# A change to a kernel

A Trainium2 kernel in Tile for eight cores. Each change is traced through the code before it is run; then its result is given, and at the end why.

## The inputs

From the reference program:

~~~python
D_MODEL = 1024
BATCH = 1
SEQ = 512
DEPTH = 2
GRID_W = 64
CTX_LEN = 256
D_MIX = D_MODEL
D_FOURIER = D_MIX // 2
FOURIER_GROUPS = 8
FOURIER_GW = D_FOURIER // FOURIER_GROUPS
D_MLSTM = D_MIX - D_FOURIER
MLSTM_HEADS = 4
MLSTM_HD = D_MLSTM // MLSTM_HEADS
N_GATE = 4 * MLSTM_HEADS
D_IN = D_FOURIER + 2 * D_MLSTM + N_GATE
CONV_K = 3
CHUNK = 128
D_FF = 2816
N_MOD = 9
FFN_RES = 0.5
EPS = 1e-6
kernel_name = "hybrid_fourier_mlstm_macaron_dit"
_drawn_inputs = setup_float32
def setup_float32(seed: int = 0) -> dict:
    key = jax.random.key(0)
    ks = jax.random.split(key, 20)
    nrm = lambda k, shape, s: jax.random.normal(k, shape, jnp.float32) * s
    forget_bias = jnp.linspace(3.0, 6.0, MLSTM_HEADS, dtype=jnp.float32)
    gb = nrm(ks[14], (DEPTH, 4, MLSTM_HEADS), 0.1)
    gb = gb + jnp.stack([jnp.zeros_like(forget_bias), forget_bias,
                         jnp.zeros_like(forget_bias), forget_bias])[None]
    return {
        "x": nrm(ks[0], (BATCH, SEQ, D_MODEL), 1.0),
        "c": nrm(ks[1], (BATCH, D_MODEL), 1.0),
        "ctx": nrm(ks[2], (BATCH, CTX_LEN, D_MODEL), 1.0),
        "c_ctx": nrm(ks[3], (D_MODEL,), 1.0),
        "w_ada": nrm(ks[4], (DEPTH, D_MODEL, N_MOD * D_MODEL), 0.5 * D_MODEL ** -0.5),
        "b_ada": nrm(ks[5], (DEPTH, N_MOD * D_MODEL), 0.02),
        "norm_w": 1.0 + nrm(ks[6], (DEPTH, 6, D_MODEL), 0.05),
        "w_ff_in": nrm(ks[7], (DEPTH, 2, D_MODEL, 2 * D_FF), D_MODEL ** -0.5),
        "w_ff_out": nrm(ks[8], (DEPTH, 2, D_FF, D_MODEL), D_FF ** -0.5),
        "w_in": nrm(ks[9], (DEPTH, D_MODEL, D_IN), D_MODEL ** -0.5),
        "w_fmix": nrm(ks[10], (DEPTH, FOURIER_GROUPS, FOURIER_GW, FOURIER_GW), FOURIER_GW ** -0.5),
        "conv_w": nrm(ks[11], (DEPTH, CONV_K, CONV_K, D_MLSTM), (CONV_K * CONV_K) ** -0.5),
        "conv_b": nrm(ks[12], (DEPTH, D_MLSTM), 0.02),
        "w_qkv": nrm(ks[13], (DEPTH, 3, MLSTM_HEADS, MLSTM_HD, MLSTM_HD), MLSTM_HD ** -0.5),
        "gate_b": gb,
        "mlstm_norm_w": 1.0 + nrm(ks[15], (DEPTH, D_MLSTM), 0.05),
        "w_out": nrm(ks[16], (DEPTH, D_MIX, D_MODEL), D_MIX ** -0.5),
    }
def setup_float32(seed=0):
    import zlib
    import numpy as np
    out = dict(_drawn_inputs(seed))
    spreads = {}
    factors = {'conv_b': 3.072, 'mlstm_norm_w': 4.469}
    for name, (base, spread) in spreads.items():
        noise = np.random.default_rng([zlib.crc32(name.encode()), seed]).standard_normal(out[name].shape)
        drawn = base * np.exp(spread * noise) if base else spread * noise
        out[name] = __import__('jax').numpy.asarray(drawn.astype(out[name].dtype))
    for name, factor in factors.items():
        out[name] = (out[name] * factor).astype(out[name].dtype)
    return out
def setup_inputs():
    return {k: jnp.asarray(v).astype(jnp.bfloat16) for k, v in setup_float32(0).items()}
~~~

## The kernel

This version passes the check below. Parts that the changes do not touch are left out, as marked.

~~~python
import numpy as np
import ml_dtypes
import concourse.bass as bass
from concourse import mybir
BF = mybir.dt.bfloat16
F32 = mybir.dt.float32
I32 = mybir.dt.int32
A = mybir.AluOpType
AF = mybir.ActivationFunctionType
GROUPS = [list(range(8))]
DBG = None
def input_shard_spec():
    four = ("core_a", "core_b")
    eight = ("core_a", "core_b", "hbm")
    return {
        "w_ff_out": (None, None, eight, None),
        "conv_w": (None, None, None, four),
        "conv_b": (None, four),
        "w_qkv": (None, None, four, None, None),
        "gate_b": (None, None, four),
        "w_fmix": (None, eight, None, None),
    }
def _bf(x):
    return np.ascontiguousarray(np.asarray(x, dtype=np.float32)).astype(ml_dtypes.bfloat16)
def _f32(x):
    return np.ascontiguousarray(np.asarray(x, dtype=np.float32))
def _tables():
    t = {}
# ... lines 29 to 59 left out
            ab[pid, 64 + g * 4 + pid // 2, 128 + g] = 1.0
            ab[pid, 96 + g * 4 + pid // 2, 128 + g] = 1.0
    t["abt"] = _bf(ab)
    selj = np.zeros((16, 8, 128))
    for R in range(8):
        for s in range(2):
            par, q = R // 4, R % 4
            selj[R * 2 + s, par * 2 + s, q * 32:(q + 1) * 32] = 1.0
            q, half = R // 2, R % 2
            selj[R * 2 + s, 4 + half * 2 + s, q * 32:(q + 1) * 32] = 1.0
    t["selj"] = _bf(selj)
    selq = np.zeros((4, 128))
    for q in range(4):
        selq[q, q * 32:(q + 1) * 32] = 1.0
    t["selq"] = _bf(selq)
    return t
MAGIC = 0x5F3759DF + 1
HID = [(0, 128), (128, 128), (256, 96)]
NEG = -3.0e38
class _Ev:
    def __init__(self):
        self.t = None
class _Driver:
    def __init__(self):
        self.now = 0.0
        self.tasks = []
        self.n = 0
    def add(self, prio, gen, at=None):
        self.n += 1
        self.tasks.append([prio, self.n, self.now if at is None else at, gen, None])
    def set(self, ev, lat=0.0):
        ev.t = self.now + lat
    def run(self):
        while self.tasks:
            best, soon = None, None
            for t in self.tasks:
                if t[4] is not None:
                    if t[4].t is None:
                        continue
                    t[2] = max(t[2], t[4].t)
                    t[4] = None
                if t[2] <= self.now:
                    if best is None or (t[0], t[1]) < (best[0], best[1]):
                        best = t
                elif soon is None or t[2] < soon:
                    soon = t[2]
            if best is None:
                assert soon is not None, "stuck"
                self.now = soon
                continue
            try:
                r = next(best[3])
            except StopIteration:
                self.tasks.remove(best)
                continue
            if isinstance(r, _Ev):
                best[4] = r
                continue
            pe, lat = r[0], r[1]
            if len(r) > 2:
                best[0] = r[2]
            self.now += pe
            best[2] = self.now + lat
def kernel(tc, ins, outs):
    nc = tc.nc
    from contextlib import ExitStack
    with ExitStack() as ctx:
        ET = mybir.EngineType
        ctx.enter_context(tc.manual_schedule(engines={ET.PE, ET.SP, ET.Pool}))
        _body(tc, nc, ins, outs, ctx)
def _body(tc, nc, ins, outs, ctx):
    one = ctx.enter_context(tc.sbuf_pool(name="one", bufs=1))
    two = ctx.enter_context(tc.sbuf_pool(name="two", bufs=2))
    thr = ctx.enter_context(tc.sbuf_pool(name="thr", bufs=3))
    pbig = ctx.enter_context(tc.psum_pool(name="pbig", bufs=4))
    pms = ctx.enter_context(tc.psum_pool(name="pms", bufs=4))
    V, S, T, G = nc.vector, nc.scalar, nc.tensor, nc.gpsimd
    out = outs[0]
    pid = nc.sync.partition_id()
    tabs = _tables()
    D = _Driver()
# ... lines 141 to 143 left out
        def matmul(*a, **k):
            last_pe[0] = T.matmul(*a, **k)
        @staticmethod
        def transpose(*a, **k):
            last_pe[0] = T.transpose(*a, **k)
    P = PE
    def dump(name, ap, dtype=BF):
        if DBG is None:
            return
        d = nc.dram_tensor("dbg_" + name, list(ap.shape), dtype)
        nc.sync.dma_start(out=d[tuple(slice(None) for _ in ap.shape)], in_=ap)
        DBG.append(name)
    def big():
        return pbig.tile([128, 512], F32, name="big", tag="big")
    def ms():
        return pms.tile([128, 512], F32, name="ms", tag="ms")
    gated = [False]
    def load(o, i):
        d = nc.sync.dma_start(out=o, in_=i)
        if gated[0] and last_pe[0] is not None:
            tc.add_manual_dep(d.ins if hasattr(d, "ins") and not isinstance(d.ins, list) else d, iname(last_pe[0]),
                              mybir.DependencyInfo(mybir.DependencyClass.Sync, mybir.DependencyReason.DATA),
                              reason="pace")
        return d
    def iname(i):
        return i.name if hasattr(i, "name") else i.ins.name
    def table(name, shape, src=None, dtype=BF):
        t = nc.inline_tensor(tabs[name], name="tab_" + name)
        tl = one.tile(shape, dtype, name=name)
        ap = t[tuple(slice(None) for _ in tabs[name].shape)]
        load(tl[:], src(ap) if src else ap)
        return tl
    K = {}
    EV = {}
    def ev(*key):
        if key not in EV:
            EV[key] = _Ev()
        return EV[key]
    wada = {}
    W1, W2, MIXW = {}, {}, {}
    bada = {}
    def piece():
        return one.tile([128, 8, 256], BF, name="piece", tag="piece", bufs=7)
    def load_ada(l, m):
        src = ins["w_ada"][l, :, :].rearrange("(k p) f -> p k f", p=128)
        bsrc = ins["b_ada"][l:l + 1, :]
        wada[l, m] = piece()
        if m == 0:
            bada[l] = one.tile([1, 1152], BF, name="bada")
        if m < 4:
            load(bada[l][:, m * 256:(m + 1) * 256], bsrc[:, bass.ds(pid * 256 + m * 2048, 256)])
            load(wada[l, m][:], src[:, :, bass.ds(pid * 256 + m * 2048, 256)])
        else:
            load(bada[l][:, 1024:1152], bsrc[:, bass.ds(pid * 128 + 8192, 128)])
            load(wada[l, m][:, :, 0:128], src[:, :, bass.ds(pid * 128 + 8192, 128)])
    def ld_small0():
        c_rows = K["c_rows"] = one.tile([16, 128], BF, name="c_rows")
        load(c_rows[0:8], ins["c"][0, :].rearrange("(k p) -> k p", p=128))
        load(c_rows[8:16], ins["c_ctx"][:].rearrange("(k p) -> k p", p=128))
        K["identb"] = table("identb", [128, 128])
    def ld_x():
        x_own = K["x_own"] = one.tile([96, 1024], BF, name="x_own", tag="yn")
        own = "(i s a) c -> s i a c"
        for s, src in ((0, ins["ctx"][0, :, :]), (1, ins["x"][0, 0:256, :]), (2, ins["x"][0, 256:512, :])):
            load(x_own[32 * s:32 * s + 32],
                 src.rearrange(own, i=2, s=8)[bass.ds(pid, 1)].rearrange("s i a c -> (s i) a c"))
    def ld_nwr(l):
        nwr = K["nwr", l] = one.tile([4, 6, 256], BF, name="nwr")
        load(nwr[:], ins["norm_w"][l, :, :].rearrange("j (q c) -> q j c", q=4))
    def ld_norm():
        K["msum"] = table("msum", [128, 128], dtype=F32)
        ld_nwr(0)
        K["selj"] = table("selj", [16, 8, 128])
        K["selq"] = table("selq", [4, 128])
    def ld_w1(l, f, part):
        if part == 0:
            W1[l, f] = two.tile([128, 8, 704], BF, name="w1")
        w = W1[l, f]
        src = ins["w_ff_in"][l, f, :, :].rearrange("(k p) f -> p k f", p=128)
        ks = slice(4 * (part // 2), 4 * (part // 2) + 4)
        o = part % 2
        load(w[:, ks, o * 352:(o + 1) * 352], src[:, ks, bass.ds(pid * 352 + o * 2816, 352)])
    def ld_w2(l, f, part):
        if part == 0:
            W2[l, f] = two.tile([128, 3, 1024], BF, name="w2")
        w = W2[l, f]
        src = ins["w_ff_out"][l, f, :, :]
        if part == 0:
            load(w[:, 0:2, :], src[0:256].rearrange("(k p) d -> p k d", p=128))
        else:
            load(w[0:96, 2, :], src[256:352])
    abt = nc.inline_tensor(tabs["abt"], name="tab_abt")
    def ld_consts(i):
        if i == 0:
            K["cs64"] = table("cs64", [64, 128])
            wf = K["wf"] = one.tile([64, 2, 64], BF, name="wf")
            load(wf[:], ins["w_fmix"][:, 0, :, :].rearrange("l c d -> c l d"))
            cw = K["cw_rows"] = one.tile([20, 128], BF, name="cw_rows")
            load(cw[0:18], ins["conv_w"][:, :, :, :].rearrange("l a b c -> (l a b) c"))
            load(cw[18:20], ins["conv_b"][:, :])
            gb = K["gb"] = one.tile([128, 8], BF, name="gb")
            load(gb[:], ins["gate_b"][:, :, :].rearrange("l g o -> (l g o)").partition_broadcast(128))
        elif i == 1:
            wv = K["wv"] = one.tile([128, 2, 64], BF, name="wv")
            load(wv[:], ins["w_qkv"][:, 2, 0, :, :].rearrange("l c e -> c l e")[:, :, bass.ds((pid % 2) * 64, 64)])
            wqkv = K["wqkv"] = one.tile([128, 2, 2, 128], BF, name="wqkv")
            for l in range(2):
                load(wqkv[:, l], ins["w_qkv"][l, 0:2, 0, :, :].rearrange("t c e -> c t e"))
            K["identf"] = table("identf", [128, 128], dtype=F32)
            K["gf"] = table("gf", [128, 3, 128], dtype=F32)
        elif i == 2:
            K["cosc"] = table("cosc", [128, 2, 256], lambda a: a.rearrange("(c p) n -> p c n", p=128))
            K["nsinc"] = table("nsinc", [128, 2, 256], lambda a: a.rearrange("(c p) n -> p c n", p=128))
            K["mask"] = table("mask", [128, 1024])
            K["sel"] = table("sel", [128, 24])
            hnw = K["hnw"] = one.tile([64, 2, 512], BF, name="hnw")
            for l in range(2):
                load(hnw[:, l, :], ins["mlstm_norm_w"][l, :].partition_broadcast(64))
        else:
            K["cosx"] = table("cosx", [128, 4, 512], lambda a: a.rearrange("(c p) n -> p c n", p=128))
            K["nsinx"] = table("nsinx", [128, 4, 512], lambda a: a.rearrange("(c p) n -> p c n", p=128))
    def ld_mix(l, i):
        src = ins["w_in"][l, :, :].rearrange("(k p) f -> p k f", p=128)
        if i == 0:
            wxm = one.tile([128, 8, 128], BF, name="wxm")
            load(wxm[:], src[:, :, bass.ds((pid // 2) * 128 + 512, 128)])
            wxfg = one.tile([128, 8, 112], BF, name="wxfg")
            G.memset(wxfg[:, :, 80:96], 0.0)
            load(wxfg[:, :, 0:64], src[:, :, bass.ds(pid * 64, 64)])
            load(wxfg[:, :, 64:80], src[:, :, 1536:1552])
            V.tensor_copy(wxfg[:, :, 96:112], wxfg[:, :, 64:80])
            ab = two.tile([112, 132], BF, name="ab")
            load(ab[:], abt[bass.ds(pid, 1), :, :].rearrange("s p f -> (s p) f"))
            MIXW[l] = [wxm, wxfg, ab, [], []]
        elif i < 3:
            w = piece()
            load(w[:], src[:, :, 768 + i * 256:1024 + i * 256])
            MIXW[l][3].append(w)
        else:
            w = piece()
            q = i - 3
            load(w[:], ins["w_out"][l, :, :].rearrange("(k p) f -> p k f", p=128)[:, :, q * 256:(q + 1) * 256])
            MIXW[l][4].append(w)
    def sev(key, lat=2500.0):
        D.set(ev(*key), lat)
    def loader():
        def w12(l, f):
            for i in range(4):
                yield lambda i=i: ld_w1(l, f, i), ("w1", l, f) if i == 3 else None, 1.1
            for i in range(2):
                yield lambda i=i: ld_w2(l, f, i), ("w2", l, f) if i == 1 else None, 1.4 if i == 0 else .6
        def first():
            yield ld_small0, ("c",), .1
            yield lambda: load_ada(0, 0), ("ada", 0, 0), 1.6
            yield ld_x, ("x",), .3
            yield ld_norm, ("norm",), .3
            for r in w12(0, 0):
                yield r
        def rest():
            for m in (1, 2, 3, 4):
                yield lambda m=m: load_ada(0, m), ("ada", 0, m), 1.6
            yield lambda: ld_consts(0), ("k", 0), .3
            yield lambda: ld_mix(0, 0), ("mix", 0), 2.5
            yield lambda: ld_consts(1), ("k", 1), .8
            yield lambda: ld_consts(2), ("k", 2), 1.5
            for i in (1, 2):
                yield lambda i=i: ld_mix(0, i), ("z", 0) if i == 2 else None, 1.6
            yield lambda: ld_consts(3), ("k", 3), 3.0
            for i in (3, 4, 5, 6):
                yield lambda i=i: ld_mix(0, i), ("wo", 0) if i == 6 else None, 1.6
            for r in w12(0, 1):
                yield r
            yield lambda: ld_nwr(1), None, .1
            for m in (0, 1, 2):
                yield lambda m=m: load_ada(1, m), ("ada", 1, m), 1.6
            for r in w12(1, 0):
                yield r
            for m in (3, 4):
                yield lambda m=m: load_ada(1, m), ("ada", 1, m), 1.6
            yield lambda: ld_mix(1, 0), ("mix", 1), 2.5
            for i in (1, 2):
                yield lambda i=i: ld_mix(1, i), ("z", 1) if i == 2 else None, 1.6
            for i in (3, 4, 5, 6):
                yield lambda i=i: ld_mix(1, i), ("wo", 1) if i == 6 else None, 1.6
            for r in w12(1, 1):
                yield r
        for fn, e, t in first():
            fn()
            if e:
                sev(e)
            yield (0, t * 1000)
        gated[0] = True
        yield ev("go")
        for fn, e, t in rest():
            fn()
            if e:
                sev(e)
            yield (0, t * 1000 * 1.8)
    onesb = one.tile([1, 128], BF, name="onesb")
    V.memset(onesb[:], 1.0)
    onesf = one.tile([128, 1], F32, name="onesf")
    V.memset(onesf[:], 1.0)
    onesf64 = one.tile([64, 128], F32, name="onesf64")
    G.memset(onesf64[:], 1.0)
    rst = {}
    for seg in "cx":
        rst[seg] = one.tile([128, 64], F32, name="rst" + seg)
        G.memset(rst[seg][:], 1.0)
        G.memset(rst[seg][:, 32:33], 0.0)
    res = [one.tile([128, 256], F32, name=f"res{s}") for s in range(3)]
    def gather(dst, src, pat, mode="repeat", stream=None):
        with tc.collective(replica_groups=GROUPS, shared_outs=[dst], sems=1, stream=stream) as cc:
            inc = cc.remote_dma_broadcast_einops(dst, src, remote_sem=cc.sems[0], **{mode: pat})
            cc.wait_inc(cc.sems[0], inc, acquire=[dst])
    def newton(v, n, parts):
        y = thr.tile([128, n], F32, name=f"nwy{n}")
        t = thr.tile([128, n], F32, name=f"nwt{n}")
# ... lines 361 to 364 left out
        for c in (-3.0, -12.0):
# ... lines 366 to 370 left out
            V.scalar_tensor_tensor(out=y, in0=t, scalar=c, in1=y, op0=A.add, op1=A.mult)
        return y
    def rstd(src):
        junk = two.tile([128, 256], BF, name="junk")
        ssq = thr.tile([128, 1], F32, name="ssq")
        S.activation(junk[:], src, AF.Square, accum_out=ssq[:])
        yield (0, 500)
        p = ms()
        P.matmul(p[:, 0:1], lhsT=K["msum"][:], rhs=ssq[:], start=True, stop=True)
        v = thr.tile([128, 1], F32, name="var")
        V.tensor_scalar(out=v[:], in0=p[:, 0:1], scalar1=1.0 / 1024, scalar2=1e-6, op0=A.mult, op1=A.add)
        return newton(v[:], 1, 128)
    MT = {}
    nwB = {}
    def setup():
        yield ev("c")
        sc_rows = one.tile([16, 128], BF, name="sc_rows")
        S.activation(sc_rows[:], K["c_rows"][:], AF.Silu)
        yield (0, 2000)
        p = ms()
        pb = p[:].bitcast(BF)
        P.transpose(out=pb[:, 0:16], in_=sc_rows[:], identity=K["identb"][0:16, 0:16])
        sc = K["sc"] = one.tile([128, 16], BF, name="sc")
        V.tensor_copy(sc[:], pb[:, 0:16])
        D.set(ev("sc"), 300)
    def setup2():
        yield ev("x")
        for s in range(3):
            for q in range(4):
                (V.tensor_copy if q % 2 else G.tensor_copy)(
                    res[s][32 * q:32 * q + 32, :], K["x_own"][32 * s:32 * s + 32, 256 * q:256 * q + 256])
            D.set(ev("res", s), 600)
        yield ev("norm")
        make_nwB(0)
    def setup3():
        yield ev("k", 0)
        cwb = K["cwb"] = one.tile([128, 20], F32, name="cwb")
        p = ms()
        pb = p[:].bitcast(BF)
        P.transpose(out=pb[:, 0:20], in_=K["cw_rows"][:], identity=K["identb"][0:20, 0:20])
        V.tensor_copy(cwb[:], pb[:, 0:20])
        gbB = K["gbB"] = one.tile([128, 8], F32, name="gbB")
        V.tensor_copy(gbB[:], K["gb"][:])
        yield (100, 500)
        for l in range(2):
            diag = K["diag", l] = one.tile([128, 9, 128], BF, name=f"diag{l}")
            for t in range(9):
                V.tensor_scalar(out=diag[:, t, :], in0=K["identb"][:],
                                scalar1=cwb[:, l * 9 + t:l * 9 + t + 1], scalar2=None, op0=A.mult)
                yield (0, 500)
            yield ev("mix", l)
            ab = MIXW[l][2]
            p = ms()
            for j in range(2):
                P.matmul(p[0:64, j * 64:(j + 1) * 64], lhsT=K["cs64"][:, j * 64:(j + 1) * 64],
                         rhs=K["wf"][:, l, :], start=True, stop=True)
            V.tensor_copy(ab[0:64, 0:128], p[0:64, 0:128])
            yield (100, 500)
            D.set(ev("ab", l), 0)
    def make_nwB(l):
        t = one.tile([128, 6, 256], BF, name="nwB")
        nwB[l, 0] = t
        for j in range(0, 6, 2):
            p = ms()
            P.matmul(p[:], lhsT=K["selq"][:], rhs=K["nwr", l][:, j:j + 2, :], start=True, stop=True)
            S.mul(t[:, j, :], p[:, 0:256], 1.0 / 16)
            S.mul(t[:, j + 1, :], p[:, 256:512], 1.0 / 16 if j == 2 else 1.0 / 32)
    def ada(l, ms_list):
        for m in ms_list:
            yield ev("ada", l, m)
        yield ev("sc")
        sc = K["sc"]
        n = sum(256 if m < 4 else 128 for m in ms_list)
        p = big()
        p2 = big() if 4 in ms_list else None
        def dst(i, m):
            return (p[32 * i:32 * i + 2, 0:256] if m < 4 else p2[0:2, 0:128]), 256 if m < 4 else 128
        for i, m in enumerate(ms_list):
            o, w = dst(i, m)
            P.matmul(o, lhsT=onesb[:, 0:2], rhs=bada[l][:, m * 256:m * 256 + w], start=True, stop=False)
        for k in range(8):
            for i, m in enumerate(ms_list):
                o, w = dst(i, m)
                P.matmul(o, lhsT=sc[:, k::8], rhs=wada[l, m][:, k, 0:w], start=False, stop=k == 7)
        mod = one.tile([2, 512], BF, name="mod")
        for i, m in enumerate(ms_list):
            o, w = dst(i, m)
            V.tensor_copy(mod[:, i * 256:i * 256 + w], o)
        allm = one.tile([16, 512], BF, name="allm")
        yield (1300, 300)
        gather(allm[:, 0:n], mod[:, 0:n], "R s f -> S (R s) f")
        yield (0, 1600)
        if (l, 0) not in nwB:
            make_nwB(l)
        def put(m, ty, srcp, cols):
            sub = m // 3
            if (l, sub, ty) not in MT:
                MT[l, sub, ty] = one.tile([128, 3, 256], BF, name=f"mt{ty}", bufs=4)
            d = MT[l, sub, ty][:, m % 3, cols]
            if m % 3 == 0:
                S.copy(d, srcp)
            elif m % 3 == 1:
                V.scalar_tensor_tensor(out=d, in0=srcp, scalar=1.0, in1=nwB[l, 0][:, 2 * sub, cols],
                                       op0=A.add, op1=A.mult)
            else:
                V.tensor_tensor(out=d, in0=srcp, in1=nwB[l, 0][:, 2 * sub + 1, cols], op=A.mult)
        selj = K["selj"]
        for i, m in enumerate(ms_list):
            if m < 4:
                for par in range(2):
                    p = ms()
                    for ty in range(2):
                        P.matmul(p[:, ty * 256:(ty + 1) * 256], lhsT=selj[:, par * 2 + ty, :],
                                 rhs=allm[:, i * 256:i * 256 + 256], start=True, stop=True)
                    for ty in (1, 0):
                        put(2 * m + par, ty, p[:, ty * 256:(ty + 1) * 256], slice(0, 256))
                    D.set(ev("mod", l, 2 * m + par), 1000)
                    yield (270, 300)
            else:
                p = ms()
                for ty in range(2):
                    for half in range(2):
# ... lines 493 to 495 left out
                    put(8, ty, p[:, ty * 256:(ty + 1) * 256], slice(0, 256))
                D.set(ev("mod", l, 8), 1000)
                yield (270, 300)
    HTt = {}
    HOWN = {}
    def pre(s, l, sub):
        ty = 1 if s == 0 else 0
        z = yield from rstd(res[s][:])
        yield (60, 1700)
        yield ev("mod", l, 3 * sub + 1)
        yield ev("mod", l, 3 * sub)
        t = two.tile([128, 256], F32, name="ht1")
        V.scalar_tensor_tensor(out=t[:], in0=res[s][:], scalar=z, in1=MT[l, sub, ty][:, 1, :],
                               op0=A.mult, op1=A.mult)
        h = two.tile([128, 256], BF, name="h")
        V.tensor_tensor(out=h[:], in0=t[:], in1=MT[l, sub, ty][:, 0, :], op=A.add)
        yield (0, 900)
        p = ms()
        pb = p[:].bitcast(BF)
        for j in range(2):
            P.transpose(out=pb[:, j * 128:(j + 1) * 128], in_=h[:, j * 128:(j + 1) * 128], identity=K["identb"][:])
        hT = one.tile([128, 8, 32], BF, name=f"hT{s}", bufs=2)
        for j in range(2):
            (S.copy if j else V.tensor_copy)(
                hT[:].rearrange("p (q j) t -> p j q t", j=2)[:, j],
                pb[:, j * 128:(j + 1) * 128].rearrange("p (q t) -> p q t", q=4))
        HT = one.tile([128, 8, 256], BF, name=f"HT{s}")
        yield (130, 300)
        gather(HT[:], hT[:].rearrange("p k t -> p (k t)"), "R p f -> S p R f")
        HTt[s] = HT[:].rearrange("p r (k i a) -> p k i r a", k=8, i=2)
        HOWN[s] = hT
        yield (0, 2300)
    def ffn(s, l, f, prio):
        yield (0, 0, prio)
        yield ev("w1", l, f)
        yield ev("w2", l, f)
        w1, w2, HT = W1[l, f], W2[l, f], HTt[s]
        act = two.tile([128, 3, 256], BF, name="act")
        for hc, (o, n) in enumerate(HID):
            p = big()
            for gu in range(2):
                for k in range(8):
                    P.matmul(p[0:n, gu * 256:(gu + 1) * 256], lhsT=w1[:, k, gu * 352 + o:gu * 352 + o + n],
                             rhs=HT[:, k], start=k == 0, stop=k == 7)
                if gu == 0:
                    if hc == 0 and s == 0 and (l, f) == (0, 0):
                        D.set(ev("go"), 0)
                    yield (1050, 0)
            sg = two.tile([128, 256], BF, name="sg")
            S.activation(sg[0:n], p[0:n, 0:256], AF.Silu)
            V.tensor_tensor(out=act[0:n, hc], in0=sg[0:n], in1=p[0:n, 256:512], op=A.mult)
            yield (1050, 0 if hc < 2 else 700)
        Y = two.tile([128, 2, 1024], BF, name="Y")
        for half in range(2):
            for i in range(2):
                p = big()
                for hc, (o, n) in enumerate(HID):
                    P.matmul(p[:], lhsT=act[0:n, hc, i * 128:(i + 1) * 128],
                             rhs=w2[0:n, hc, half * 512:(half + 1) * 512], start=hc == 0, stop=hc == 2)
                (S.copy if i else V.tensor_copy)(Y[:, i, half * 512:(half + 1) * 512], p[:])
                yield (790, 0)
        yield (0, 700, prio - 1000)
        Z = one.tile([128, 8, 256], BF, name="Z")
        with tc.collective(replica_groups=GROUPS, shared_outs=[Z[:]], sems=1) as cc:
            t = 0
            for q in range(4):
                t += cc.remote_dma_broadcast_einops(
                    Z[32 * q:32 * q + 32], Y[:, :, q * 256:(q + 1) * 256], remote_sem=cc.sems[0],
                    rearrange="R (S a) i c -> S (i a) R c")
            cc.wait_inc(cc.sems[0], t, acquire=[Z[:]])
        yield (0, 2700)
        p = ms()
        for r in range(8):
            P.matmul(p[:, 0:256], lhsT=K["identb"][:], rhs=Z[:, r], start=r == 0, stop=r == 7)
        yield (1050, 0)
        return p[:, 0:256]
    def post(s, l, sub, y):
        ty = 1 if s == 0 else 0
        z = yield from rstd(y)
        yield (60, 1700)
        yield ev("mod", l, 3 * sub + 2)
        u = two.tile([128, 256], F32, name="u")
        V.scalar_tensor_tensor(out=u[:], in0=y, scalar=z, in1=MT[l, sub, ty][:, 2, :],
                               op0=A.mult, op1=A.mult)
        V.tensor_tensor(out=res[s][:], in0=res[s][:], in1=u[:], op=A.add)
        yield (0, 900)
    class Seg:
        pass
    SEG = {}
    NCH = {"c": 2, "x": 4}
    c0_of = {"c": 0, "x": 2}
    def get_seg(l, g):
        if (l, g) in SEG:
            return SEG[l, g]
        o = SEG[l, g] = Seg()
        n = NCH[g]
        o.n = n
        if g == "c":
            o.pad = one.tile([128, 258], BF, name="padc")
        else:
            o.pad = one.tile([128, 10, 66], BF, name="padx")
        V.memset(o.pad[:], 0.0)
        o.xmT = one.tile([128, n * 128], BF, name="xmT" + g)
        o.PQ = one.tile([128, n, 128], BF, name="PQ" + g)
        o.IG = one.tile([128, 64], F32, name="IG" + g)
        o.FG = one.tile([128, 64], F32, name="FG" + g)
        o.VE = one.tile([128, n, 65], BF, name="VE" + g)
        V.memset(o.IG[:], 0.0)
        V.memset(o.FG[:], 0.0)
        V.memset(o.VE[:, :, 64:65], 1.0)
        return o
    def order(g, d):
        n = NCH[g]
        return list(range(n)) if d == 0 else list(range(n))[::-1]
    def proj(s, l):
        g = "c" if s == 0 else "x"
# ... lines 612 to 615 left out
        HT = HTt[s]
# ... lines 617 to 628 left out
        XF = two.tile([112, 256], BF, name="XF")
        S.copy(XF[:], p[0:112, 256:512])
        V.tensor_tensor(out=XF[96:112], in0=p[96:112, 256:512], in1=XF[96:112], op=A.subtract)
        yield (1050, 1300)
        p = ms()
        pv = p[:, 0:264].rearrange("p (c f) -> p c f", c=2)
        for i in range(2):
            P.matmul(pv[:, i], lhsT=XF[:, i * 128:(i + 1) * 128], rhs=ab[:], start=True, stop=True)
        bs = o.n - 2 - j0
        for gi in range(4):
            t = (o.IG, o.FG)[gi % 2]
            b = K["gbB"][:, l * 4 + gi:l * 4 + gi + 1]
            if gi < 2:
                V.tensor_scalar(out=t[:, j0:j0 + 2], in0=pv[:, :, 128 + gi], scalar1=b, scalar2=None, op0=A.add)
            else:
                V.tensor_scalar(out=t[:, 32 + bs:34 + bs], in0=pv[:, 1::-1, 128 + gi], scalar1=b, scalar2=None, op0=A.add)
        S.copy(o.PQ[:, j0:j0 + 2, :], pv[:, :, 0:128])
        p = ms()
        for i in range(2):
            c = j0 + i
            P.matmul(p[:, i * 64:(i + 1) * 64], lhsT=o.xmT[:, c * 128:(c + 1) * 128], rhs=K["wv"][:, l, :],
                     start=True, stop=True)
        V.tensor_copy(o.VE[:, j0:j0 + 2, 0:64], p[:, 0:128].rearrange("p (c f) -> p c f", c=2))
        D.set(ev("proj", l, s), 1300)
        yield (250, 0)
    def fourier(l, g):
        o = get_seg(l, g)
        n = o.n
        YF = one.tile([128, n, 64], BF, name="YF" + g)
        cs, ns = (K["cosc"], K["nsinc"]) if g == "c" else (K["cosx"], K["nsinx"])
        p = ms()
        for i in range(n):
            m = 0
            for c in range(n):
                for tb, f0 in ((cs, 0), (ns, 64)):
                    P.matmul(p[:, i * 64:(i + 1) * 64], lhsT=tb[:, c, i * 128:(i + 1) * 128],
                             rhs=o.PQ[:, c, f0:f0 + 64], start=m == 0, stop=m == 2 * n - 1)
                    m += 1
        V.tensor_copy(YF[:], p[:, 0:n * 64].rearrange("p (c f) -> p c f", f=64))
        yield (66 * n * n, 400)
        YFg = one.tile([16 * n, 8, 64], BF, name="YFg" + g)
        gather(YFg[:], YF[:], "R (S a) c f -> S (c a) R f", "rearrange")
        o.yT = one.tile([128, 8, 16 * n], BF, name="yT" + g)
        yield (0, 2200)
        to_yT(o, YFg[:].rearrange("p r f -> p (r f)"), 0)
        yield (200, 300)
        o.yf_done = True
    def to_yT(o, src, k0):
        w = 16 * o.n
        p = ms()
        pb = p[:].bitcast(BF)
        for j in range(4):
            P.transpose(out=pb[:, j * w:(j + 1) * w], in_=src[:, j * 128:(j + 1) * 128],
                        identity=K["identb"][0:w, 0:w])
        V.tensor_copy(o.yT[:, k0:k0 + 4, :], pb[:, 0:4 * w].rearrange("p (k t) -> p k t", k=4))
    def zgate(l, g):
        o = get_seg(l, g)
        yield ev("z", l)
        yield ev("k", 2)
        wz = MIXW[l][3]
        ss = (0,) if g == "c" else (1, 2)
        w = 16 * o.n
        hs = [HOWN[s] for s in ss]
        pz = big()
        for q in range(2):
            for k in range(8):
                for i, s in enumerate(ss):
                    P.matmul(pz[32 * i:32 * i + 32, q * 256:(q + 1) * 256], lhsT=hs[i][:, k, :],
                             rhs=wz[q][:, k, :], start=k == 0, stop=k == 7, tile_position=(0, 32 * i))
            yield (1050, 0)
        zt = one.tile([64, 512], BF, name="zt")[0:w]
        S.activation(zt, pz[0:w, :], AF.Tanh, scale=0.5)
        o.ZW = one.tile([w, 512], BF, name="ZW" + g)
        V.scalar_tensor_tensor(out=o.ZW[:], in0=zt, scalar=1.0, in1=K["hnw"][0:w, l, :], op0=A.add, op1=A.mult)
    def qkv(l, g, need_q):
        o = get_seg(l, g)
        n = o.n
        w = n * 128
        cwb, diag, wq = K["cwb"], K["diag", l], K["wqkv"]
        ks = 128.0 ** -0.5
        cvT = one.tile([128, w], BF, name="cvT" + g)
        p = big()
        if g == "c":
            for t in range(3):
                P.matmul(p[:, 0:256], lhsT=diag[:, 3 + t, :], rhs=o.pad[:, t:t + 256], start=t == 0, stop=t == 2)
            yield (400, 0)
        else:
            for t in range(9):
                P.matmul(p[:], lhsT=diag[:, t, :], rhs=o.pad[:, t // 3:t // 3 + 8, t % 3:t % 3 + 64],
                         start=t == 0, stop=t == 8)
# ... lines 719 to 723 left out
        o.KT = one.tile([128, n, 128], BF, name="KT" + g)
        if need_q:
            o.qT = one.tile([128, w], BF, name="qT" + g)
            kT = one.tile([128, w], BF, name="kT" + g)
# ... lines 728 to 739 left out
        yield (66 * n, 500)
        D.set(ev("KT", l, g), 300)
        if need_q:
            p = big()
# ... lines 744 to 746 left out
            o.Sc = one.tile([128, n, 128], BF, name="Sc" + g)
            S.copy(o.Sc[:], p[:, 0:w].rearrange("p (c f) -> p c f", c=n))
            yield (66 * n, 0)
            D.set(ev("S", l, g), 700)
    def gates(l, g, need_q):
        o = get_seg(l, g)
        n = o.n
        identf, gf = K["identf"], K["gf"]
        def t64(name, rows=128, cols=64):
            return one.tile([rows, cols], F32, name=name + g)
# ... lines 757 to 763 left out
        yield (0, 3000)
        pa = ms()
        for d in range(2):
            q = pa[32 * d:32 * d + 32, 0:128]
# ... lines 768 to 779 left out
        MR = t64("MR", 64, 33)
# ... lines 781 to 793 left out
        M = t64("M", 64, 128)
# ... lines 795 to 800 left out
        if need_q:
            AHL = one.tile([128, 128], BF, name="AHL" + g)
            S.copy(AHL[0:64], Ar[:])
            V.tensor_tensor(out=AHL[64:128], in0=Ar[:], in1=AHL[0:64], op=A.subtract)
            MHL = one.tile([128, 128], BF, name="MHL" + g)
# ... lines 806 to 810 left out
        yield (0, 4500)
        pc = ms()
        P.matmul(pc[:, 64:128], lhsT=D2[:], rhs=identf[0:64, 0:64], start=True, stop=True)
        P.matmul(pc[:, 192:256], lhsT=onesf64[:], rhs=D4[:], start=True, stop=True)
# ... lines 815 to 822 left out
        EC = one.tile([128, 4, 2, n], F32, name="EC" + g)
# ... lines 824 to 830 left out
        yield (700, 0)
        D.set(ev("EC", l, g), 500)
        if need_q:
            W = o.W = one.tile([128, 2 * n, 128], BF, name="W" + g)
            for b in range(n // 2):
# ... lines 836 to 846 left out
                yield (800, 0)
            D.set(ev("W", l, g), 800)
        if g == "c":
            p = ms()
            P.matmul(p[0:64, 0:1], lhsT=PR[:], rhs=onesf[:], start=True, stop=True)
            b1, b2 = t64("b1", 64, 32), t64("b2", 64, 32)
# ... lines 853 to 856 left out
            V.tensor_tensor(out=o.minit[:], in0=MR[:, n:n + 1], in1=b2[:, n - 1:n], op=A.add)
            D.set(ev("minit", l), 1000)
    def states(l, g):
        o = get_seg(l, g)
# ... lines 861 to 863 left out
        EC, VE = o.EC, o.VE
        m = n if g == "c" else n - 1
        VW = one.tile([128, 2, m, 65], BF, name="VW" + g)
# ... lines 867 to 874 left out
        for d in range(2):
            for sl in range(m):
                P.matmul(pv[:, d, sl], lhsT=o.KT[:, order(g, d)[sl], :], rhs=VW[:, d, sl, :], start=True, stop=True)
        CF = o.CF = one.tile([128, 2, m, 65], F32, name="CF" + g)
        if g == "c":
            V.tensor_copy(CF[:, :, 0, :], pv[:, :, 0])
        else:
            yield ev("C", l)
            c = SEG[l, "c"]
            for d in range(2):
                V.scalar_tensor_tensor(out=CF[:, d, 0, :], in0=c.CF[:, d, 1, :], scalar=EC[:, 3, d, 0:1],
                                       in1=pv[:, d, 0], op0=A.mult, op1=A.add)
        for sl in range(1, m):
            for d in range(2):
                V.scalar_tensor_tensor(out=CF[:, d, sl, :], in0=CF[:, d, sl - 1, :], scalar=EC[:, 3, d, sl:sl + 1],
                                       in1=pv[:, d, sl], op0=A.mult, op1=A.add)
        o.CB = one.tile([128, 2, m, 65], BF, name="CB" + g)
        S.copy(o.CB[:], CF[:])
        yield (33 * 2 * m, 0)
        D.set(ev("C", l) if g == "c" else ev("Cx", l), 1500)
    def mlstm_out(l, g):
        o = get_seg(l, g)
# ... lines 897 to 899 left out
        VE, W, EC = o.VE, o.W, o.EC
        PB = W
        NM = one.tile([128, 2, n, 65], F32, name="NM" + g)
        pis = []
        for d in range(2):
# ... lines 905 to 908 left out
            pin = pi[:, 0:n * 65].rearrange("p (s f) -> p s f", s=n)
            for sl in range(n):
                P.matmul(pin[:, sl], lhsT=PB[:, d * n + sl, :], rhs=VE[:, order(g, d)[sl], :], start=True, stop=True)
            pis.append(pin)
            yield (40 * n, 0)
        yield ev("C", l) if g == "c" else ev("Cx", l)
        c = SEG[l, "c"]
        s0 = 1 if g == "c" else 0
        for d in range(2):
            pq = big()
            pqn = pq[:, 0:n * 65].rearrange("p (s f) -> p s f", s=n)
            for sl in range(s0, n):
                cc = order(g, d)[sl]
                if g == "c":
                    cp = o.CB[:, d, sl - 1, :]
                else:
                    cp = c.CB[:, d, 1, :] if sl == 0 else o.CB[:, d, sl - 1, :]
                P.matmul(pqn[:, sl], lhsT=o.qT[:, cc * 128:(cc + 1) * 128], rhs=cp, start=True, stop=True)
            V.tensor_tensor(out=NM[:, d, s0:], in0=pqn[:, s0:],
                            in1=EC[:, 0, d, s0:].unsqueeze(2).to_broadcast([128, n - s0, 65]), op=A.mult)
# ... lines 929 to 932 left out
        den = one.tile([128, 2, n], F32, name="den" + g)
# ... lines 934 to 939 left out
        HS = one.tile([128, n, 64], BF, name="HS" + g)
# ... lines 941 to 943 left out
        Hg = one.tile([w, 8, 64], BF, name="Hg" + g)
        gather(Hg[:], HS[:], "R (S a) c f -> S (c a) R f", "rearrange")
        yield (0, 1900)
        st = one.tile([w, 4, 6], F32, name="st" + g)
        mv = one.tile([w, 4, 2], F32, name="mv" + g)
# ... lines 949 to 953 left out
        v = one.tile([w, 4], F32, name="hv" + g)
# ... lines 955 to 957 left out
        yn = one.tile([64, 4, 128], F32, name="yn", tag="yn")[0:w]
# ... lines 959 to 961 left out
        ym = one.tile([64, 512], BF, name="ym")[0:w]
# ... lines 963 to 965 left out
        yield (200, 0)
        D.set(ev("yT", l, g), 300)
    def mixer(l, g, need_q, prio):
        for s in ((0,) if g == "c" else (1, 2)):
            yield ev("proj", l, s)
        D.add(prio, gates(l, g, need_q))
        D.add(prio + 1, qkv(l, g, need_q))
        D.add(prio + 2, states(l, g))
        if need_q:
            D.add(prio + 3, mlstm_out(l, g))
            D.add(prio + 4, fourier(l, g))
            D.add(prio + 5, zgate(l, g))
    def outproj(s, l):
        g = "c" if s == 0 else "x"
        yield ev("yT", l, g)
        yield ev("wo", l)
        yT, wo = SEG[l, g].yT, MIXW[l][4]
        o = 32 if s == 2 else 0
        po = ms()
        for k in range(8):
            for q in range(4):
                P.matmul(po[32 * q:32 * q + 32, 0:256], lhsT=yT[:, k, o:o + 32], rhs=wo[q][:, k, :],
                         start=k == 0, stop=k == 7, tile_position=(0, 32 * q))
        yield (1050, 0)
        return po[:, 0:256]
    def stream(s):
        bulk = 5000 if s else 6000
        chain = bulk - 1000 + s
        yield (0, 0, chain)
        yield ev("res", s)
        yield from pre(s, 0, 0)
        for l in range(2):
            y = yield from ffn(s, l, 0, (4000 + s) if l == 0 else bulk + s)
            yield from post(s, l, 0, y)
            yield from pre(s, l, 1)
            yield from proj(s, l)
            if s == 0 and l == 1:
                return
            y = yield from outproj(s, l)
            yield from post(s, l, 1, y)
            yield from pre(s, l, 2)
            y = yield from ffn(s, l, 1, bulk + s)
            yield from post(s, l, 2, y)
            if l == 0:
                yield from pre(s, 1, 0)
        ob = two.tile([128, 256], BF, name="h")
        V.tensor_copy(ob[:], res[s][:])
        yield (0, 300)
        OG = one.tile([128, 8, 256], BF, name=f"HT{s}")
        gather(OG[:], ob[:], "R p f -> S p R f")
        dst = out[0, (s - 1) * 256:s * 256, :].rearrange("(i r a) (q c) -> q i a r c", i=2, r=8, q=4)
        for q in range(4):
            for i in range(2):
                (nc.sync if (q + i) % 2 else nc.scalar).dma_start(
                    out=dst[q, i], in_=OG[32 * q + 16 * i:32 * q + 16 * i + 16])
    D.add(0, loader())
    D.add(10, setup())
    D.add(20, setup2())
    D.add(11, ada(0, [0]))
    D.add(30, setup3())
    D.add(12, ada(0, [1, 2]))
    D.add(13, ada(0, [3, 4]))
    D.add(14, ada(1, [0]))
    D.add(15, ada(1, [1, 2]))
    D.add(16, ada(1, [3, 4]))
    for s in range(3):
        D.add(40 + s, stream(s))
    for l in range(2):
        D.add(100, mixer(l, "c", l == 0, 300))
        D.add(100, mixer(l, "x", True, 200))
    D.run()
    K["_est"] = D.now
~~~

## The check

Each version is built for the chip and then run in the instruction-level simulator with its race detector on. The run must end, and the outputs must be finite and agree with the reference within bounds. A version can fail by a data race, a semaphore race, a deadlock, NaN or inf, wrong values, a read of memory that it has not written, or a refusal by the build. The simulator fills memory that was never written with NaN and refuses most reads of bytes that still belong to an earlier tile. Tile gives a tile its slot at its first write; tiles of one tag take their slots in the order in which the code first writes them, while other ready work may be reordered; a deadlock over slots is found when the kernel is built. The race detector takes semaphore waits and drains, with what follows from them, as order. Queue order serves between TensorE's matmuls and transposes, except in the row-tile case below; on another engine it does not order a compute instruction's write after an earlier compute instruction's read, whatever the distance. It also counts as data races, when nothing orders them, two engines on one PSUM bank and 32-partition quadrant, reads included; two matmuls from different row tiles of one tiling mode into one bank and quadrant; and two Pool instructions in which different Q7 cores both read or both write the same 16 partitions, the cores being counted from each operand's start partition. A wait on an engine's compute instruction covers its earlier compute instructions. Most reads of SBUF or PSUM bytes last written under another tensor's name are refused, padding included.

## Change 1, to the kernel above

~~~diff
--- before.py
+++ after.py
@@ -76,6 +76,7 @@
 MAGIC = 0x5F3759DF + 1
 HID = [(0, 128), (128, 128), (256, 96)]
 NEG = -3.0e38
+RING = 7
 class _Ev:
     def __init__(self):
         self.t = None
@@ -111,6 +112,8 @@
                 r = next(best[3])
             except StopIteration:
                 self.tasks.remove(best)
+                continue
+            if r is None:
                 continue
             if isinstance(r, _Ev):
                 best[4] = r
@@ -183,7 +186,7 @@
     W1, W2, MIXW = {}, {}, {}
     bada = {}
     def piece():
-        return one.tile([128, 8, 256], BF, name="piece", tag="piece", bufs=7)
+        return one.tile([128, 8, 256], BF, name="piece", tag="piece", bufs=RING)
     def load_ada(l, m):
         src = ins["w_ada"][l, :, :].rearrange("(k p) f -> p k f", p=128)
         bsrc = ins["b_ada"][l:l + 1, :]
@@ -284,6 +287,16 @@
             q = i - 3
             load(w[:], ins["w_out"][l, :, :].rearrange("(k p) f -> p k f", p=128)[:, :, q * 256:(q + 1) * 256])
             MIXW[l][4].append(w)
+    LEFT = {}
+    def done(key, n):
+        LEFT[key] = LEFT.get(key, n) - 1
+        if LEFT[key] == 0:
+            D.set(ev("free", key), 0)
+    pieces = []
+    def next_piece(key):
+        pieces.append(key)
+        i = len(pieces) - 1 - RING
+        return [ev("free", pieces[i])] if i >= 0 else []
     def sev(key, lat=2500.0):
         D.set(ev(*key), lat)
     def loader():
@@ -292,53 +305,54 @@
                 yield lambda i=i: ld_w1(l, f, i), ("w1", l, f) if i == 3 else None, 1.1
             for i in range(2):
                 yield lambda i=i: ld_w2(l, f, i), ("w2", l, f) if i == 1 else None, 1.4 if i == 0 else .6
-        def first():
-            yield ld_small0, ("c",), .1
-            yield lambda: load_ada(0, 0), ("ada", 0, 0), 1.6
-            yield ld_x, ("x",), .3
-            yield ld_norm, ("norm",), .3
-            for r in w12(0, 0):
-                yield r
-        def rest():
-            for m in (1, 2, 3, 4):
-                yield lambda m=m: load_ada(0, m), ("ada", 0, m), 1.6
-            yield lambda: ld_consts(0), ("k", 0), .3
-            yield lambda: ld_mix(0, 0), ("mix", 0), 2.5
-            yield lambda: ld_consts(1), ("k", 1), .8
-            yield lambda: ld_consts(2), ("k", 2), 1.5
-            for i in (1, 2):
-                yield lambda i=i: ld_mix(0, i), ("z", 0) if i == 2 else None, 1.6
-            yield lambda: ld_consts(3), ("k", 3), 3.0
-            for i in (3, 4, 5, 6):
-                yield lambda i=i: ld_mix(0, i), ("wo", 0) if i == 6 else None, 1.6
-            for r in w12(0, 1):
-                yield r
-            yield lambda: ld_nwr(1), None, .1
-            for m in (0, 1, 2):
-                yield lambda m=m: load_ada(1, m), ("ada", 1, m), 1.6
-            for r in w12(1, 0):
-                yield r
-            for m in (3, 4):
-                yield lambda m=m: load_ada(1, m), ("ada", 1, m), 1.6
-            yield lambda: ld_mix(1, 0), ("mix", 1), 2.5
-            for i in (1, 2):
-                yield lambda i=i: ld_mix(1, i), ("z", 1) if i == 2 else None, 1.6
-            for i in (3, 4, 5, 6):
-                yield lambda i=i: ld_mix(1, i), ("wo", 1) if i == 6 else None, 1.6
-            for r in w12(1, 1):
-                yield r
-        for fn, e, t in first():
+        def run(fn, e, t, waits=(), slow=1.0):
+            for w in waits:
+                yield w
             fn()
             if e:
                 sev(e)
-            yield (0, t * 1000)
+            yield (0, t * 1000 * slow)
+        yield from run(ld_small0, ("c",), .1)
+        yield from run(lambda: load_ada(0, 0), ("ada", 0, 0), 1.6, next_piece(("ada", 0, 0)))
+        yield from run(ld_x, ("x",), .3)
+        yield from run(ld_norm, ("norm",), .3)
+        for r in w12(0, 0):
+            yield from run(*r)
         gated[0] = True
         yield ev("go")
-        for fn, e, t in rest():
-            fn()
-            if e:
-                sev(e)
-            yield (0, t * 1000 * 1.8)
+        sl = 1.8
+        def ada_(l, ms):
+            for m in ms:
+                yield from run(lambda m=m: load_ada(l, m), ("ada", l, m), 1.6, next_piece(("ada", l, m)), sl)
+        def wz_(l):
+            for i in (1, 2):
+                yield from run(lambda i=i: ld_mix(l, i), ("z", l) if i == 2 else None, 1.6, next_piece(("z", l)), sl)
+        def wo_(l):
+            for i in (3, 4, 5, 6):
+                yield from run(lambda i=i: ld_mix(l, i), ("wo", l) if i == 6 else None, 1.6, next_piece(("wo", l)), sl)
+        def w12_(l, f, prev):
+            for w in prev:
+                yield ev("free", ("ffn",) + w)
+            for r in w12(l, f):
+                yield from run(*r, slow=sl)
+        yield from ada_(0, (1, 2, 3, 4))
+        yield from run(lambda: ld_consts(0), ("k", 0), .3, (), sl)
+        yield from run(lambda: ld_mix(0, 0), ("mix", 0), 2.0, (), sl)
+        yield from run(lambda: ld_consts(1), ("k", 1), .8, (), sl)
+        yield from run(lambda: ld_consts(2), ("k", 2), 1.0, (), sl)
+        yield from wz_(0)
+        yield from run(lambda: ld_consts(3), ("k", 3), 2.4, (), sl)
+        yield from wo_(0)
+        yield from w12_(0, 1, [])
+        yield from run(lambda: ld_nwr(1), None, .1, (), sl)
+        yield from ada_(1, (0, 1, 2))
+        yield from w12_(1, 0, [(0, 0)])
+        yield from ada_(1, (3, 4))
+        yield ev("free", ("proj", 0))
+        yield from run(lambda: ld_mix(1, 0), ("mix", 1), 2.0, (), sl)
+        yield from wz_(1)
+        yield from wo_(1)
+        yield from w12_(1, 1, [(0, 1)])
     onesb = one.tile([1, 128], BF, name="onesb")
     V.memset(onesb[:], 1.0)
     onesf = one.tile([128, 1], F32, name="onesf")
@@ -452,6 +466,8 @@
             for i, m in enumerate(ms_list):
                 o, w = dst(i, m)
                 P.matmul(o, lhsT=sc[:, k::8], rhs=wada[l, m][:, k, 0:w], start=False, stop=k == 7)
+        for m in ms_list:
+            done(("ada", l, m), 1)
         mod = one.tile([2, 512], BF, name="mod")
         for i, m in enumerate(ms_list):
             o, w = dst(i, m)
@@ -538,7 +554,7 @@
                     P.matmul(p[0:n, gu * 256:(gu + 1) * 256], lhsT=w1[:, k, gu * 352 + o:gu * 352 + o + n],
                              rhs=HT[:, k], start=k == 0, stop=k == 7)
                 if gu == 0:
-                    if hc == 0 and s == 0 and (l, f) == (0, 0):
+                    if hc == 0 and ev("go").t is None:
                         D.set(ev("go"), 0)
                     yield (1050, 0)
             sg = two.tile([128, 256], BF, name="sg")
@@ -554,6 +570,7 @@
                              rhs=w2[0:n, hc, half * 512:(half + 1) * 512], start=hc == 0, stop=hc == 2)
                 (S.copy if i else V.tensor_copy)(Y[:, i, half * 512:(half + 1) * 512], p[:])
                 yield (790, 0)
+        done(("ffn", l, f), 2 if (l, f) == (1, 1) else 3)
         yield (0, 700, prio - 1000)
         Z = one.tile([128, 8, 256], BF, name="Z")
         with tc.collective(replica_groups=GROUPS, shared_outs=[Z[:]], sems=1) as cc:
@@ -649,6 +666,7 @@
             P.matmul(p[:, i * 64:(i + 1) * 64], lhsT=o.xmT[:, c * 128:(c + 1) * 128], rhs=K["wv"][:, l, :],
                      start=True, stop=True)
         V.tensor_copy(o.VE[:, j0:j0 + 2, 0:64], p[:, 0:128].rearrange("p (c f) -> p c f", c=2))
+        done(("proj", l), 3)
         D.set(ev("proj", l, s), 1300)
         yield (250, 0)
     def fourier(l, g):
@@ -696,6 +714,7 @@
                     P.matmul(pz[32 * i:32 * i + 32, q * 256:(q + 1) * 256], lhsT=hs[i][:, k, :],
                              rhs=wz[q][:, k, :], start=k == 0, stop=k == 7, tile_position=(0, 32 * i))
             yield (1050, 0)
+        done(("z", l), 2 if l == 0 else 1)
         zt = one.tile([64, 512], BF, name="zt")[0:w]
         S.activation(zt, pz[0:w, :], AF.Tanh, scale=0.5)
         o.ZW = one.tile([w, 512], BF, name="ZW" + g)
@@ -986,12 +1005,13 @@
             for q in range(4):
                 P.matmul(po[32 * q:32 * q + 32, 0:256], lhsT=yT[:, k, o:o + 32], rhs=wo[q][:, k, :],
                          start=k == 0, stop=k == 7, tile_position=(0, 32 * q))
+        done(("wo", l), 3 if l == 0 else 2)
         yield (1050, 0)
         return po[:, 0:256]
     def stream(s):
         bulk = 5000 if s else 6000
         chain = bulk - 1000 + s
-        yield (0, 0, chain)
+        yield (0, 0, 30 + s)
         yield ev("res", s)
         yield from pre(s, 0, 0)
         for l in range(2):
~~~

### Trace

**Step 1. The hunks.**
- `RING = 7`, used in `piece()` as `bufs=RING`: same seven slots of tag `piece`, same shape.
- `_Driver.run`: a yielded `None` now leaves the task ready.
- `LEFT`, `done`, `pieces`, `next_piece`: build-time counters and `_Ev` objects, with no chip semaphore.
- `loader` is rewritten: same loads in the same order, with waits on `("free", ...)` events and smaller time estimates for mix and consts.
- `ada`, `ffn`, `proj`, `zgate`, `outproj` each call `done`.
- `go` is set by whichever stream first reaches hc 0 of an ffn.
- `stream` starts at priority `30 + s` instead of 4000 to 6000.
No added line issues a chip instruction; only the emission order can move, which the manual schedule fixes on PE, SP and Pool.

**Step 2. Driver and helper syntax.** Does any generator yield `None` and spin? `run` yields events from `waits` and then `(0, t * 1000 * slow)`. `w12` yields triples that are consumed by `yield from run(*r)`, so no raw triple reaches the driver. `run(*r, slow=sl)` fits `run(fn, e, t, waits=(), slow=1.0)`. The lambdas bind `m` and `i`. Closed.

**Step 3. Event keys.** `next_piece` waits on the key of the piece seven earlier, for an ada piece `ev("free", ("ada", l, m))`; `done(("ada", l, m), 1)` sets the same key. `("z", l)`, `("wo", l)` and `("proj", 0)` match likewise. `ev("free", ("ffn",) + w)` with w = (0, 0) gives `("free", ("ffn", 0, 0))`, the key of `done(("ffn", l, f), ...)`. Closed by `D.set(ev("free", key), 0)`.

**Step 4. Counts.** The mixers are started with `mixer(l, "c", l == 0, 300)` and `mixer(l, "x", True, 200)`. zgate therefore runs twice for layer 0 and once for layer 1, matching `2 if l == 0 else 1`. outproj runs for three streams in layer 0 and, because stream 0 returns in layer 1, for two then. proj runs three times per layer. ffn (0,0), (0,1) and (1,0) run three times and (1,1) twice. All counts are exact, so no event fires early or never.

**Step 5. The piece ring by hand.** Indices: 0 to 4 are ada(0,0..4), 5 and 6 z0, 7 to 10 wo0, 11 to 13 ada(1,0..2), 14 and 15 ada(1,3..4), 16 and 17 z1, 18 to 21 wo1.
- Index 7 to 10 wait on 0 to 3, ada(0,0..3). `ada(0, [3, 4])` also needs ada(0,4), index 4, which is already loaded.
- Index 11 waits on ada(0,4); 12 and 13 wait on z0. zgate needs `("z", 0)`, `("k", 2)` and proj of layer 0, whose printed inputs were loaded earlier.
- Index 14 to 17 wait on wo0, meaning three outprojs. They need `yT` and `wo` of layer 0, loaded earlier.
- Index 18 to 21 wait on ada(1,0..3), all loaded by then, with `ld_nwr(1)` ahead of them.
Does any wait need a load that stands behind it? None is found, so the `assert soon is not None, "stuck"` is not reached through the ring.

**Step 6. The other loader waits.** `w12_(1, 0, [(0, 0)])` waits on three ffn(0,0), whose weights are loaded in the first part. `w12_(1, 1, [(0, 1)])` waits on ffn(0,1), loaded earlier by `w12_(0, 1, [])`. `two` has two slots for w1 and w2, so (0,1) takes the second slot with no wait, and (1,0) takes that of (0,0). `ev("free", ("proj", 0))` precedes `ld_mix(1, 0)`, which reloads the one-slot `wxm` and `wxfg`. Parts of proj are left out, but its `done` stands at its end. No cycle.

**Step 7. Does done fire before the last read is emitted?** In ada it follows all matmuls on `wada`; in outproj it follows all reads of `wo`; in zgate it follows both q loops; in ffn it follows the w2 matmuls. The next load is hence emitted after the readers, and Tile orders the DMA behind their completion through the slot release. SP thus waits on PE instructions emitted before it, and so does the pacing edge to `last_pe[0]`.

**Step 8. One-slot tiles outside the ring.** `bada` is retaken at `load_ada(1, 0)`, which waits for ada(0,4); all `bada[0]` reads are emitted by then. `nwr` is retaken by `ld_nwr(1)`. Its readers are in `make_nwB(0)`, run by setup2 at roughly 4.5 µs of driver time, far ahead. `nwB` for layer 1 is made in `ada(1, [0])`, behind the ada(0) puts.

**Step 9. MT, four slots per ty.** The order is (0,0), (0,1), (0,2), (1,0), (1,1), (1,2). (1,1) replaces (0,0) and is first written by `ada(1, [1, 2])`, whose pieces wait on z0; every proj, and so every post(s,0,0), is emitted by then. (1,2) replaces (0,1) and is first written by `ada(1, [3, 4])`, whose pieces wait on wo0. post(s,0,1) still reads (0,1) after outproj's `done`: is it too late? Its path takes 1050 + 500 + 60 + 1700 = 3310 ns plus contention. The ada path takes 2880 for the first piece, 2500 latency, 1300 + 300, then 1600: about 8580 ns. The margin is about 5 µs, and bulk ffn chunks of 1050 ns do not use it up. Closed on the driver's estimates.

**Step 10. The stream's early priority.** `pre(s, 0, 0)` now runs at 30 to 32, below setup2's 20 in urgency. `msum` is emitted by `ld_norm` at about 2.0 µs, and `ev("res", s)` fires at about 4.8 µs, so each read follows its write. Three values `z` may be held at once; `thr` has three slots, and the fourth rstd is post(0,0,0), after pre(0) consumed its own. ffn then sets its own priority, as before.

**Step 11. PSUM ring `ms`, four banks.** y from ffn or outproj holds a bank until post reads it, and rstd's msum matmul comes one 500 ns yield later. `make_nwB(1)` takes three banks and the first put a fourth, with no yield between. If that block landed between y's allocation and the msum matmul, PE would wait for y's bank while y's release waits on a later PE instruction: a build deadlock. The block occurs once for layer 1; each window is about 1.5 µs plus contention. Nothing printed places it inside one, but left-out lines keep the exact time from being formed. This stays a possible fault only.

**Step 12. The go event.** `ev("go").t is None` makes it set once. Streams wait for `("w1", 0, 0)` and `("w2", 0, 0)`, both loaded before `yield ev("go")`. Priority 4000 + s still favours stream 0. Closed.

**Step 13. Weighing.** No added line changes arithmetic, shapes or memory size. The waits make slot reuse follow the readers' emission, with matching keys, exact counts and no cycle. The riskiest new access is the reload of a piece slot, closed by `done` standing after the last matmul on it. The remaining risk is the schedule-dependent `ms` ring of step 11, or a left-out line sensitive to the new order, and it would show as a deadlock. The forecast is a pass.

Verdict before the run: it passes the check (chance of passing: 82 in 100).

### Result

The version passed the check.

## Why change 1 passed

A near version deadlocked:

~~~text
concourse.bass_interp.DeadlockException: Deadlock detected!
Tile VEx_2818 (needed by I-2821, InstMemset from kernel.py::605) is waiting for a slot of tag 'VEx' (without tag= or offset=, a tile's tag is its name) of pool 'one' (bufs=1); all of that tag's slots are held by VEx_1062.
Tile piece_1416 (needed by I-1418, InstDMACopy from kernel.py::162) is waiting for a slot of tag 'piece' (without tag= or offset=, a tile's tag is its name) of pool 'one' (bufs=7); all of that tag's slots are held by piece_1045, piece_1354, piece_672, piece_728, piece_880, piece_946, piece_982.
If the tiles on a line above must be live at the same time, raise bufs= for their tag or give some of them another tag.
[cut]
~~~

From that version to this one (the hunks that bear on the fault; 5 others are left out):

~~~diff
--- before.py
+++ after.py
@@ -285,4 +288,14 @@
             load(w[:], ins["w_out"][l, :, :].rearrange("(k p) f -> p k f", p=128)[:, :, q * 256:(q + 1) * 256])
             MIXW[l][4].append(w)
+    LEFT = {}
+    def done(key, n):
+        LEFT[key] = LEFT.get(key, n) - 1
+        if LEFT[key] == 0:
+            D.set(ev("free", key), 0)
+    pieces = []
+    def next_piece(key):
+        pieces.append(key)
+        i = len(pieces) - 1 - RING
+        return [ev("free", pieces[i])] if i >= 0 else []
     def sev(key, lat=2500.0):
         D.set(ev(*key), lat)
@@ -293,51 +306,52 @@
             for i in range(2):
                 yield lambda i=i: ld_w2(l, f, i), ("w2", l, f) if i == 1 else None, 1.4 if i == 0 else .6
-        def first():
-            yield ld_small0, ("c",), .1
-            yield lambda: load_ada(0, 0), ("ada", 0, 0), 1.6
-            yield ld_x, ("x",), .3
-            yield ld_norm, ("norm",), .3
-            for r in w12(0, 0):
-                yield r
-        def rest():
-            for m in (1, 2, 3, 4):
-                yield lambda m=m: load_ada(0, m), ("ada", 0, m), 1.6
-            yield lambda: ld_consts(0), ("k", 0), .3
-            yield lambda: ld_mix(0, 0), ("mix", 0), 2.5
-            yield lambda: ld_consts(1), ("k", 1), .8
-            yield lambda: ld_consts(2), ("k", 2), 1.5
-            for i in (1, 2):
-                yield lambda i=i: ld_mix(0, i), ("z", 0) if i == 2 else None, 1.6
-            yield lambda: ld_consts(3), ("k", 3), 3.0
-            for i in (3, 4, 5, 6):
-                yield lambda i=i: ld_mix(0, i), ("wo", 0) if i == 6 else None, 1.6
-            for r in w12(0, 1):
-                yield r
-            yield lambda: ld_nwr(1), None, .1
-            for m in (0, 1, 2):
-                yield lambda m=m: load_ada(1, m), ("ada", 1, m), 1.6
-            for r in w12(1, 0):
-                yield r
-            for m in (3, 4):
-                yield lambda m=m: load_ada(1, m), ("ada", 1, m), 1.6
-            yield lambda: ld_mix(1, 0), ("mix", 1), 2.5
-            for i in (1, 2):
-                yield lambda i=i: ld_mix(1, i), ("z", 1) if i == 2 else None, 1.6
-            for i in (3, 4, 5, 6):
-                yield lambda i=i: ld_mix(1, i), ("wo", 1) if i == 6 else None, 1.6
-            for r in w12(1, 1):
-                yield r
-        for fn, e, t in first():
+        def run(fn, e, t, waits=(), slow=1.0):
+            for w in waits:
+                yield w
             fn()
             if e:
                 sev(e)
-            yield (0, t * 1000)
+            yield (0, t * 1000 * slow)
+        yield from run(ld_small0, ("c",), .1)
+        yield from run(lambda: load_ada(0, 0), ("ada", 0, 0), 1.6, next_piece(("ada", 0, 0)))
+        yield from run(ld_x, ("x",), .3)
+        yield from run(ld_norm, ("norm",), .3)
+        for r in w12(0, 0):
+            yield from run(*r)
         gated[0] = True
         yield ev("go")
-        for fn, e, t in rest():
-            fn()
-            if e:
-                sev(e)
-            yield (0, t * 1000 * 1.8)
+        sl = 1.8
+        def ada_(l, ms):
+            for m in ms:
+                yield from run(lambda m=m: load_ada(l, m), ("ada", l, m), 1.6, next_piece(("ada", l, m)), sl)
+        def wz_(l):
+            for i in (1, 2):
+                yield from run(lambda i=i: ld_mix(l, i), ("z", l) if i == 2 else None, 1.6, next_piece(("z", l)), sl)
+        def wo_(l):
+            for i in (3, 4, 5, 6):
+                yield from run(lambda i=i: ld_mix(l, i), ("wo", l) if i == 6 else None, 1.6, next_piece(("wo", l)), sl)
+        def w12_(l, f, prev):
+            for w in prev:
+                yield ev("free", ("ffn",) + w)
+            for r in w12(l, f):
+                yield from run(*r, slow=sl)
+        yield from ada_(0, (1, 2, 3, 4))
+        yield from run(lambda: ld_consts(0), ("k", 0), .3, (), sl)
+        yield from run(lambda: ld_mix(0, 0), ("mix", 0), 2.0, (), sl)
+        yield from run(lambda: ld_consts(1), ("k", 1), .8, (), sl)
+        yield from run(lambda: ld_consts(2), ("k", 2), 1.0, (), sl)
+        yield from wz_(0)
+        yield from run(lambda: ld_consts(3), ("k", 3), 2.4, (), sl)
+        yield from wo_(0)
+        yield from w12_(0, 1, [])
+        yield from run(lambda: ld_nwr(1), None, .1, (), sl)
+        yield from ada_(1, (0, 1, 2))
+        yield from w12_(1, 0, [(0, 0)])
+        yield from ada_(1, (3, 4))
+        yield ev("free", ("proj", 0))
+        yield from run(lambda: ld_mix(1, 0), ("mix", 1), 2.0, (), sl)
+        yield from wz_(1)
+        yield from wo_(1)
+        yield from w12_(1, 1, [(0, 1)])
     onesb = one.tile([1, 128], BF, name="onesb")
     V.memset(onesb[:], 1.0)
@@ -453,4 +467,6 @@
                 o, w = dst(i, m)
                 P.matmul(o, lhsT=sc[:, k::8], rhs=wada[l, m][:, k, 0:w], start=False, stop=k == 7)
+        for m in ms_list:
+            done(("ada", l, m), 1)
         mod = one.tile([2, 512], BF, name="mod")
         for i, m in enumerate(ms_list):
@@ -697,4 +715,5 @@
                              rhs=wz[q][:, k, :], start=k == 0, stop=k == 7, tile_position=(0, 32 * i))
             yield (1050, 0)
+        done(("z", l), 2 if l == 0 else 1)
         zt = one.tile([64, 512], BF, name="zt")[0:w]
         S.activation(zt, pz[0:w, :], AF.Tanh, scale=0.5)
@@ -987,4 +1006,5 @@
                 P.matmul(po[32 * q:32 * q + 32, 0:256], lhsT=yT[:, k, o:o + 32], rhs=wo[q][:, k, :],
                          start=k == 0, stop=k == 7, tile_position=(0, 32 * q))
+        done(("wo", l), 3 if l == 0 else 2)
         yield (1050, 0)
         return po[:, 0:256]
~~~

The easiest place to break is the seven-slot `piece` ring. SP and PE are under `manual_schedule`, so their emission order is fixed. A load emitted before the readers of the slot it needs holds every later SP load. If PE then meets an instruction that needs one of those loads ahead of the readers, nothing moves.

This version keeps that right with `return [ev("free", pieces[i])] if i >= 0 else []`, where `i = len(pieces) - 1 - RING`. `run` yields these events before `fn()`. They are set by `done` only after the last matmul on the old piece in `ada`, `zgate` and `outproj`.

The near version's loader lacked these waits and went by estimates such as `yield (0, t * 1000 * 1.8)`. Its message shows the result: `piece_1416`, needed by DMA I-1418, found all seven slots held. `VEx_2818`, held up by `VEx_1062`, is likely downstream: a later segment waits for readers that cannot run. The exact PE instruction closing the cycle is not named.

The passing kernel before the change had the same unguarded loader, its time estimates included; likely only the emission order that its other lines gave kept the loads behind the readers. The lines in which the near version differs from that kernel, the `go` test and the stream's start priority, are printed in change 1's diff. The rule comes from the message and the manual order in the code. A build deadlock gives no program for a chip.

The trace in hindsight. The forecast was right. Steps 5 and 7 decided it: the ring mapping recounts correctly (7 to 10 on 0 to 3, 11 on 4, 12 and 13 on z0, 14 to 17 on wo0, 18 to 21 on ada(1,0..3)), and each `done` follows the last reader. Step 4's counts also recount. No step that the verdict rests on is false. Step 1's "instead of 4000 to 6000" is loose: `chain = bulk - 1000 + s` gives 5000, 4001 and 4002.

Step 9 closed on driver estimates (3310 against 8580 ns), not on a line. Step 11's "PE would wait for y's bank" rested on a guess that slots rotate: the message speaks of a wait when all slots are held, and `make_nwB`'s banks are freed by its `S.mul`. The pass settles both doubts for this schedule. Steps 6 and 11 touched left-out lines.

To carry over. When loads into a small slot ring are emitted in a fixed manual order by estimated time, check that each load is emitted only after the last reader of the piece one ring length earlier, and that the release count equals the number of reading calls.
